# A change to a kernel

A Trainium2 kernel in raw Bass. Each change is traced through the code before it is run; then its result is given, and at the end why.

## The inputs

From the reference program:

~~~python
D_MODEL = 1024
BATCH = 1
SEQ = 512
DEPTH = 2
GRID_W = 64
CTX_LEN = 256
NORM_EPS = 1e-6
NA_HEADS = 8
NA_HEAD_DIM = 64
NA_WIDTH = NA_HEADS * NA_HEAD_DIM
NA_MAX_ROWS = 8
NA_COLS = 16
HY_WIDTH = D_MODEL - NA_WIDTH
HY_ORDER = 2
HY_SHORT = 3
HY_EMB = 33
HY_BANDS = (HY_EMB - 1) // 2
HY_FFN = 64
HY_MIN_DECAY = math.log(1e-2) / 1.5
HY_MAX_DECAY = math.log(1e-2) / 0.3
EVEN_IN = 3 * NA_WIDTH + (HY_ORDER + 1) * HY_WIDTH
RW_HEAD = 64
RW_HEADS = D_MODEL // RW_HEAD
RW_DECAY_LORA = 64
RW_AAA_LORA = 64
RW_GATE_LORA = 160
RW_GN_EPS = 64e-5
FFN_HIDDEN = -(-8 * D_MODEL // (3 * 256)) * 256
N_EVEN = (DEPTH + 1) // 2
N_ODD = DEPTH // 2
kernel_name = 'hybrid_natten_hyena_rwkv7_dit'
~~~

The reference program's inputs, by name, type and shape:

~~~text
x: float32 [1, 512, 1024]
c: float32 [1, 1024]
ctx: float32 [1, 256, 1024]
c_ctx: float32 [1024]
mod_w: float32 [2, 1024, 6144]
mod_b: float32 [2, 6144]
norm_g: float32 [2, 4, 1024]
ffn_w1: float32 [2, 1024, 2816]
ffn_w3: float32 [2, 1024, 2816]
ffn_w2: float32 [2, 2816, 1024]
mix_w_in: float32 [1, 1024, 3072]
mix_w_out: float32 [1, 1024, 1024]
na_rpb: float32 [1, 8, 15, 31]
hy_short_w: float32 [1, 3, 1536]
hy_short_b: float32 [1, 1536]
hy_pos_w1: float32 [1, 33, 64]
hy_pos_b1: float32 [1, 64]
hy_pos_w2: float32 [1, 64, 64]
hy_pos_b2: float32 [1, 64]
hy_pos_w3: float32 [1, 64, 2048]
hy_sin_freq: float32 [1, 64]
hy_skip: float32 [1, 2, 512]
rw_mu: float32 [1, 6, 1024]
rw_w_rkv: float32 [1, 3, 1024, 1024]
rw_w_o: float32 [1, 1024, 1024]
rw_w0: float32 [1, 2, 1024]
rw_w1: float32 [1, 2, 1024, 64]
rw_w2: float32 [1, 2, 64, 1024]
rw_a0: float32 [1, 2, 1024]
rw_a1: float32 [1, 2, 1024, 64]
rw_a2: float32 [1, 2, 64, 1024]
rw_g1: float32 [1, 1024, 160]
rw_g2: float32 [1, 160, 1024]
rw_k_k: float32 [1, 1024]
rw_k_a: float32 [1, 1024]
rw_r_k: float32 [1, 2, 16, 64]
rw_ln_w: float32 [1, 1024]
rw_ln_b: float32 [1, 1024]
~~~

## The kernel

This version passes the check below. Parts that the changes do not touch are left out, as marked.

~~~python
import concourse.bass as bass
from concourse import mybir
from contextlib import ExitStack
import numpy as np
import math
F32 = mybir.dt.float32
F32R = mybir.dt.float32r
ALU = mybir.AluOpType
ACT = mybir.ActivationFunctionType
AX_X = mybir.AxisListType.X
D = 1024
L = 512
C = 256
T = L + C
CT = D // 128
F = 2816
FT = F // 128
HALF = T // 2
# ... lines 19 to 27 left out
CH = 64
# ... lines 29 to 36 left out
def shape_constants():
    f4 = np.float32
# ... lines 39 to 51 left out
    for n in (L, C):
# ... lines 53 to 55 left out
        halves = np.concatenate([np.arange(0, n, 2), np.arange(1, n, 2)])
# ... lines 57 to 61 left out
    t["deltas"] = np.tile(np.abs(np.linspace(lo, hi, HW, dtype=f4))[None], (128, 1))
    s, q = np.arange(64)[:, None], np.arange(64)[None, :]
# ... lines 64 to 69 stand in the diff
    t["run"] = run
    t["ident2"] = np.tile(np.eye(64, dtype=f4), (2, 1))
    return t
def hybrid_dit_kernel(nc, a, out):
    ctx = ExitStack()
    with ctx:
        def sb(name, shape, dt=F32):
            return ctx.enter_context(nc.sbuf_tensor(name, shape, dt))
        def sem(name):
            return ctx.enter_context(nc.semaphore(name))
        PS = ctx.enter_context(nc.psum_tensor("PS", [128, 8, 512], F32))
        NROWS = (80, 96, 104, 80)
        PBASE = (0, 80, 176, 280)
# ... lines 83 to 86 left out
        with ExitStack() as places:
            ARENA = [places.enter_context(nc.sbuf_tensor(name, [128, n], F32)) for name, n in (
# ... lines 89 to 104 left out
        PC = sb("PC", [128, sum(NROWS)])
        modT = sb("modT", [128, 2, 48, 2])
        DER = sb("DER", [128, 2, 4, 2, 8])
        small = sb("small", [128, 64])
# ... lines 109 to 111 left out
        def carve(base, sizes):
            views, at = [], 0
            for n in sizes:
                views.append(base[:, at:at + n])
                at += n
            assert at <= base.shape[1], (at, base.shape)
            return views
# ... lines 119 to 123 left out
        SW_COL, SB_COL, SKIP_COL, MU_COL = (PBASE[2] + x for x in (0, 36, 48, 56))
        W0_COL, A0_COL, KK_COL, KA_COL, RK_COL, LNW_COL, LNB_COL = (PBASE[3] + x for x in (0, 16, 32, 40, 48, 64, 72))
        def halves(bank, n=T):
            if n == T:
                return PS[:, bank:bank + 2, 0:HALF]
            return PS[:, bank, 0:n]
        def as_halves(ap, n=T):
            return ap.rearrange("p (h t) -> p h t", h=2) if n == T else ap
# ... lines 132 to 173 left out
        def dense_load(sp, d, first=False):
# ... lines 175 to 222 left out
        def split_first_pe(pe, d, before, tiles_before, slots=2):
# ... lines 224 to 382 left out
        def norm_pe(pe, q, n, before, tiles=range(CT)):
# ... lines 384 to 563 left out
        def queries(tile, u):
            return tile[..., 128 * (u % 6):128 * (u % 6) + 128]
# ... lines 566 to 791 left out
        KR, ARG = carve(hyc[:, 240:1264], [HALF, HALF])
# ... lines 793 to 811 left out
            def done(self, ins, at):
                self.made += 1
                assert self[at] == self.made, at
                ins.then_inc(self.sem, 1)
# ... lines 816 to 1025 left out
            def turned(r, k, bank):
                act.wait_ge(HPE.sem, HPE[f"zt{r}.{k}"])
                HAC.done(nc.scalar.activation(ZTS[r % 2][:, k, :], PS[:, bank, 0:HW], ACT.Copy), f"zt{r}.{k}")
# ... lines 1029 to 1630 left out
        TC = 64
        NCH = T // TC
        NLAT = L // TC
        NX = NCH
        BK = 16
        NBLK = NX * 2 * (TC // BK)
        DEC0 = math.exp(-0.5)
        KDIR, RDIR, V0, V1, KK, KS, SG0, SU0, AA0, KT0, SG1, SU1, AA1, KT1, KM, ENDS, IDENT2, HONES = carve(
# ... lines 1639 to 1646 stand in the diff
        VD, SG, SU, AA, KT, KIN = (V0, V1), (SG0, SG1), (SU0, SU1), (AA0, AA1), (KT0, KT1), (KIN0, KIN1)
        ENDS = ENDS.rearrange("p (b e x) -> p b e x", b=2, e=2)
        RT = RT.rearrange("p (b e t) -> p b e t", b=2, e=2)
# ... lines 1650 to 1655 stand in the diff
        CD = CD.rearrange("p (e h w j t) -> p e h w j t", e=2, h=2, w=2, j=4)
        VTT = VTT.rearrange("p (j c) -> p j c", j=6)
        TOKB, TOKK = (x.rearrange("p (e j c) -> p e j c", e=2, j=6) for x in (TOKB, TOKK))
        XY = XY.rearrange("p (a h j t) -> p a h j t", a=5, h=2, j=6)
        MT, NE = (x.rearrange("p (e w j t) -> p e w j t", e=2, w=2, j=6) for x in (MT, NE))
        RSTEP = RSTEP.rearrange("p (w e j t) -> p w e j t", w=2, e=2, j=4)
        MK = MK.rearrange("p (e a t) -> p e a t", e=2, a=2)
        LV = LV.rearrange("p (e t) -> p e t", e=2)
        BLK, YB, PROD, XB = (x[0:NBLK, :] for x in (BLK, YB, PROD, XB))
# ... lines 1665 to 1671 stand in the diff
        x_back = sem("x_back")
        scan_in = sem("scan_in")
# ... lines 1674 to 1676 left out
        v_in = sem("v_in")
        lora2_in = sem("lora2_in")
        gate2_in = sem("gate2_in")
        cols_halved = sem("cols_halved")
        blk_out = sem("blk_out")
        blk_back = sem("blk_back")
# ... lines 1683 to 1688 stand in the diff
        act_done = sem("act_done")
        pool_done = sem("pool_done")
# ... lines 1691 to 1693 left out
        class Marks(dict):
# ... lines 1695 to 1702 left out
            def done(self, ins, name, n):
                self.made += 1
                assert self[name, n] == self.made, (name, n)
# ... lines 1706 to 1732 stand in the diff
        FRONT_FREE = {"l00": (AC, "t00"), "l01": (AC, "t01"), "l10": (AC, "t10"), "l11": (AC, "t11"),
                      "A_0": (DV, "mA_0"), "A_1": (DV, "mA_1"), "cg": (AC, "gt"), "KD_0": (DV, "mD_0"),
# ... lines 1735 to 1739 left out
        def front_bank(name, n):
            return 4 + 2 * (FRONT_TURN[name, n] % 2)
# ... lines 1742 to 1747 left out
        def here(n):
            return 0 <= n < CT
        def projections_sp(sp, scan):
# ... lines 1751 to 1763 left out
            for t in range(len(PROJECTIONS) - 6, len(PROJECTIONS)):
# ... lines 1765 to 1770 stand in the diff
            g2, g2s = (a["rw_g2"][0, r0:r1, :].rearrange("r (c d) -> c r d", d=128) for r0, r1 in ((0, 128), (128, GLORA)))
# ... lines 1772 to 1788 left out
            sp.dma_start(HONES, a["headones"]).then_inc(hones_in, 16)
# ... lines 1790 to 1795 stand in the diff
            sp.dma_start(RUN, a["run"]).then_inc(scan_in, 16)
            sp.dma_start(MK, a["grammask"]).then_inc(scan_in, 16)
# ... lines 1798 to 1801 left out
            for i, n, c in ROUNDS:
                if here(c) and c:
                    sp.wait_ge(pe_done, PEM["l11", n])
                    lora_of(c)
# ... lines 1806 to 1820 stand in the diff
                        sp.wait_ge(kept_out[slot], 16 * CT)
                    sp.wait_ge(slots_used, 4 * value.base + 3 * CT)
                if here(c) and c:
                    sp.wait_ge(dve_done, DV["accr", n])
                    keys_of(c)
                    queries_of(c)
                    sp.wait_ge(pe_done, PEM["tV", n])
# ... lines 1828 to 1830 left out
                if here(n):
                    if here(i):
                        sp.wait_ge(pe_done, PEM["cg", i])
                    sp.dma_start(G2S, g2[n]).then_inc(gate2_in, 16)
                    sp.dma_start(G2S2[0:GR, :], g2s[n]).then_inc(gate2_in, 16)
                    for k, src, mark in ((2, YB, "sub"), (0, XB, "turn")):
                        sp.wait_ge(pool_done, PO[mark, n])
                        sp.dma_start(inv_dram[k:k + 2].rearrange("e x p b s t -> (x p b) e (s t)"),
                                     src.rearrange("q (e n) -> q e n", e=2)).then_inc(inv16_out, 16)
                        if mark == "sub":
                            sp.dma_start(turned_dram.rearrange("e j p b s t -> (j p b) e (s t)"),
# ... lines 1842 to 1862 stand in the diff
                s = t % SLOTS
# ... lines 1864 to 1870 left out
        def scan_pool(pool):
            sub = Chain(pool, sub_step)
# ... lines 1873 to 1889 stand in the diff
                    at = BK * s + s + 1
                    coef = strided(BLK[:, at:at + 1], (back - at, 2), (0, rows), (1, cols))
# ... lines 1892 to 1902 left out
                pool.wait_ge(pool_done, PO["sub", n])
                PO.done(nc.gpsimd.tensor_copy(XB.rearrange("q (e s t) -> q e s t", e=2, s=BK),
                                              YB.rearrange("q (e s t) -> q e t s", e=2, s=BK)), "turn", n)
                for e in range(2):
# ... lines 1907 to 1914 stand in the diff
                if k >= 2:
                    was, m = FRONT_ORDER[k - 2]
                    by, mark = FRONT_FREE.get(was, (AC, was))
                    pe.wait_ge(by.sem, by[mark, m])
                    if was == "cg":
                        pe.wait_ge(dve_done, DV["bonus", m])
                else:
                    pe.wait_ge(kept_tile, 2 * CT)
                return front_bank(name, n)
# ... lines 1924 to 1947 left out
            def tokens(n, name, src):
                b = front(name, n)
                for k in range(6):
                    last = nc.tensor.transpose(PS[:, b + k // 3, 128 * (k % 3):128 * (k % 3) + 128],
                                               src[:, 128 * k:128 * k + 128], ident[:, :])
# ... lines 1953 to 1959 stand in the diff
                pe.wait_ge(pool_done, PO["off_1", i])
# ... lines 1961 to 1973 left out
            def sweep(i, k, e):
# ... lines 1975 to 1981 stand in the diff
                else:
                    pe.wait_ge(dve_done, DV[f"u{k - 1}_{e}", i])
                u = {1: XY[:, 2 + e], 2: UO[:, e], 3: UE[:, e]}[k]
                for j in range(6):
                    for h, p in HQ:
                        kr, orow = (H2[p], H2[p ^ h]) if k % 2 else (H2[p ^ h], H2[p])
# ... lines 1988 to 1991 left out
            def turned(n, e):
                name = f"kT_{e}"
                b = front(name, n)
                for j in range(6):
                    for h, q in HQ:
                        t = slice(128 * j + 64 * q, 128 * j + 64 * q + 64)
                        last = nc.tensor.matmul(PS[H2[q ^ h], b + h, 64 * j:64 * j + 64], KIN[e][H2[h], t], IDENT2[H2[h], :],
                                                start=True, stop=True)
                PEM.done(last, name, n)
# ... lines 2001 to 2013 left out
            def gram_keys(n, e):
                name = f"KD_{e}"
                b = front(name, n)
                for j in range(4):
                    for p, pr in enumerate(H2):
                        t = slice(128 * j + 64 * p, 128 * j + 64 * p + 64)
                        for h, hr in enumerate(H2):
                            last = nc.tensor.matmul(PS[pr, b + h, 128 * j:128 * j + 128], SU[e][hr, t],
                                                    beside(RT[hr, n % 2, e, t], KIN[e][hr, t]), start=True, stop=True)
                PEM.done(last, name, n)
# ... lines 2024 to 2034 left out
            def value_gram(n, e):
                name = f"BV_{e}"
                b = front(name, n)
                pe.wait_ge(dve_done, DV[f"mL_{e}", n])
                pe.wait_ge(act_done, AC["tV", n])
                for j in range(6):
                    for h, p in HQ:
                        last = nc.tensor.matmul(PS[H2[p ^ h], b + h, 64 * j:64 * j + 64], KM[H2[p], e, h, j, :],
                                                VTT[H2[p], j, H2[h]], start=True, stop=True)
                PEM.done(last, name, n)
# ... lines 2045 to 2099 left out
            def outputs_carried(i):
# ... lines 2101 to 2110 left out
            def turned_sums(bank, src, groups):
                for j in range(groups):
                    last = nc.tensor.matmul(PS[:, bank, 2 * j:2 * j + 2], src[:, 128 * j:128 * j + 128],
                                            HONES[:, 0:128:64], start=True, stop=True)
                return last
            def chain(i, n):
                for e in range(2):
                    now, was = order(e)[n], order(e)[n - 1]
                    if n > 1:
                        pe.wait_ge(dve_done, DV[f"st{e}_{n - 1}", i])
                    for hr in H2:
                        last = nc.tensor.matmul(PS[hr, e, 0:64], MT[hr, e, now % 2, now // 2, :],
                                                NE[hr, e, was % 2, was // 2, :], start=True, stop=True)
                    PEM.done(last, f"c{e}_{n}", i)
            for i, n, c in ROUNDS:
                if here(i):
                    coupling(i)
# ... lines 2128 to 2135 stand in the diff
                    pe.wait_ge(dve_done, DV["bt_0", n])
                    pe.wait_ge(act_done, AC["first_0", n])
                    gram(n, 0)
                if here(i):
                    sweep(i, 3, 1)
                    pe.wait_ge(dve_done, DV["u3_0", i])
                    pe.wait_ge(act_done, AC["bv_1", i])
                    solve(i, "oo_0", [(0, j) for j in range(4)])
                    pe.wait_ge(dve_done, DV["u3_1", i])
                    solve(i, "oo_1", [(1, j) for j in range(4)])
                if here(n):
                    pe.wait_ge(dve_done, DV["bt_1", n])
                    pe.wait_ge(act_done, AC["first_1", n])
                    gram(n, 1)
                    if n == 0:
# ... lines 2151 to 2161 stand in the diff
                    turned(n, 0)
                if here(i):
                    transition_rest(i)
                    states(i, 0)
                if here(i - 1):
                    b = front("vr", i - 1)
                    pe.wait_ge(act_done, AC["vwide", i - 1])
# ... lines 2169 to 2209 left out
                if here(n):
                    pe.wait_ge(dve_done, DV["kt_1", n])
# ... lines 2212 to 2225 stand in the diff
                    pe.wait_ge(act_done, AC["ksq", c])
                    PEM.done(turned_sums(b, KS, 6), "kk", c)
# ... lines 2228 to 2238 stand in the diff
                    for j in range(6):
                        last = nc.tensor.transpose(PS[:, b + j // 3, 128 * (j % 3):128 * (j % 3) + 128],
                                                   KS[:, 128 * j:128 * j + 128], ident[:, :])
# ... lines 2242 to 2247 stand in the diff
                if here(i):
                    pe.wait_ge(act_done, AC["ys", i])
                    PEM.done(nc.tensor.matmul(PS[:, 3, 0:L], HONES, YS, start=True, stop=True), "mean", i)
# ... lines 2251 to 2254 left out
        def scan_act(act):
            def tangent(n, e, k):
                act.wait_ge(pe_done, PEM[f"l{e}{k}", n])
                AC.done(nc.scalar.activation(as_halves((SG, AA)[k][e]), halves(front_bank(f"l{e}{k}", n)), ACT.Tanh,
                                             scale=0.5, bias=pcol((PW0, PA0)[k] + e, n)), f"t{e}{k}", n)
# ... lines 2260 to 2265 left out
            def ends(n, e):
                last = (TC - 1, 0)[e]
                act.wait_ge(act_done, AC[f"ep_{e}", n])
# ... lines 2269 to 2275 stand in the diff
                first = (0, TC - 1)[e]
                act.wait_ge(dve_done, DV["kmul", n])
                AC.done(nc.scalar.activation(chunked(KIN[e])[:, :, first:first + 1], chunked(KK)[:, :, first:first + 1],
                                             ACT.Copy), f"first_{e}", n)
            def coupled(i, name, dst):
                act.wait_ge(pe_done, PEM[name, i])
                b = back_bank(name)
                AC.done(nc.scalar.activation(dst, PS[:, b:b + 2, 0:HALF], ACT.Copy), name, i)
            def tokens(n, name, dst):
                act.wait_ge(pe_done, PEM[name, n])
                AC.done(nc.scalar.activation(dst.rearrange("p (g k) c -> p g k c", g=2),
                                             halves(front_bank(name, n)).rearrange("p g (k c) -> p g k c", k=3), ACT.Copy),
                        name, n)
            def turned(n, e):
                act.wait_ge(pe_done, PEM[f"kT_{e}", n])
                AC.done(nc.scalar.activation(KINT[:, e].rearrange("p h j t -> p h (j t)"), paired(front_bank(f"kT_{e}", n)),
                                             ACT.Copy), f"kT_{e}", n)
            def paired(b):
                return PS[:, b:b + 2, 0:HALF]
            def solved(i, name, dst, src):
# ... lines 2296 to 2304 stand in the diff
                if here(i):
                    coupled(i, "tx", TX.rearrange("p e j t -> p e (j t)"))
# ... lines 2307 to 2321 left out
                if here(i):
# ... lines 2323 to 2328 stand in the diff
                    ends(n, 1)
                    if n == 0:
                        yield
                if here(i):
# ... lines 2333 to 2335 left out
                    b = back_bank("oo_2")
# ... lines 2337 to 2351 stand in the diff
                if here(i):
                    act.wait_ge(pe_done, PEM["cg", i])
                    if i:
                        act.wait_ge(dve_done, DV["z", i - 1])
                    AC.done(nc.scalar.activation(GTS, PS[:, front_bank("cg", i) + 1, 0:L], ACT.Copy), "gt", i)
                if i == CT - 1:
                    act.wait_ge(pe_done, PEM["n_1", i])
                    for k in range(CT - 1):
                        nc.scalar.activation(ZH[:, k, :], Z[:, k, :], ACT.Copy).then_inc(input_hi, 1)
                if here(n):
                    turned(n, 1)
                    tokens(n, "tV", VTT)
                    tokens(n, "tB_0", TOKB[:, 0])
# ... lines 2365 to 2371 stand in the diff
                        act.wait_ge(dve_done, DV["ba_1", n])
                    AC.done(nc.scalar.activation(KK, KDIR, ACT.Copy, scale=pcol(PKK, c)), "kc", c)
                    act.wait_ge(act_done, AC["kc", c])
# ... lines 2375 to 2380 stand in the diff
                if here(c):
                    act.wait_ge(dve_done, DV["krec", c])
# ... lines 2383 to 2396 left out
                if here(i):
                    act.wait_ge(dve_done, DV["cen", i])
# ... lines 2399 to 2402 left out
        def scan_dve(v):
            v.wait_ge(gains_ready, NMOD)
# ... lines 2405 to 2410 stand in the diff
                v.wait_ge(dve_done, DV[name, n])
            def banked(b):
                return PS[:, b:b + 2, 0:HALF].rearrange("p h (j t) -> p h j t", t=TC)
            def sweep(i, k, e):
# ... lines 2415 to 2421 stand in the diff
                b = back_bank(name)
# ... lines 2423 to 2429 stand in the diff
            def keys(n, e):
                chunked = lambda x: x.rearrange("p (j t) -> p j t", t=TC)
                v.wait_ge(act_done, AC[f"ep_{e}", n])
                now, before = ((slice(1, TC), slice(0, TC - 1)), (slice(0, TC - 1), slice(1, TC)))[e]
                DV.done(nc.vector.tensor_tensor(chunked(KIN[e])[:, :, now], chunked(KK)[:, :, now],
# ... lines 2435 to 2444 stand in the diff
                DV.done(nc.vector.tensor_tensor(RT[:, n % 2, e, :], RDIR, SG[e][:, 0:L], ALU.mult), f"rt_{e}", n)
            def direct(n, e):
                DV.done(nc.vector.tensor_tensor(KT[e], KT[e], KDIR, ALU.mult), f"kd_{e}", n)
            def decayed(n, e):
                after(f"kd_{e}", n)
                DV.done(nc.vector.tensor_tensor(SU[e], KT[e], SU[e], ALU.mult), f"kt_{e}", n)
# ... lines 2451 to 2483 left out
            def transition_rest(i):
                v.wait_ge(pe_done, PEM["mr_2", i])
                b = back_bank("mr_2")
                for e in range(2):
                    DV.done(nc.vector.tensor_tensor(MT[:, e, :, 4:6, :], banked(b)[:, :, 2 * e:2 * e + 2, :],
                                                    IDENT2.unsqueeze(1).unsqueeze(1).broadcast_to([128, 2, 2, TC]), ALU.add),
                            f"m5_{e}", i)
            def states(i, e):
                v.wait_ge(pe_done, PEM[f"n_{e}", i])
                ends = ENDS[:, i % 2, e, :].rearrange("p (j w) -> p w j", w=2).unsqueeze(3).broadcast_to([128, 2, 6, TC])
                DV.done(nc.vector.tensor_tensor(NE[:, e], banked(back_bank(f"n_{e}")), ends, ALU.mult), f"n_{e}", i)
            def steps(i, *which):
                for k in which:
                    for e in range(2):
                        now = order(e)[k]
                        v.wait_ge(pe_done, PEM[f"c{e}_{k}", i])
                        at = NE[:, e, now % 2, now // 2, :]
                        DV.done(nc.vector.scalar_tensor_tensor(at, PS[:, e, 0:64], ENDS[:, i % 2, e, now:now + 1], at,
                                                               ALU.mult, ALU.add), f"st{e}_{k}", i)
            for i, n, c in ROUNDS:
# ... lines 2504 to 2509 stand in the diff
                    sweep(i, 1, 0)
# ... lines 2511 to 2531 left out
                if here(i - 1):
                    v.wait_ge(act_done, AC["groot", i - 1])
                    DV.done(nc.vector.reciprocal(VROOT, VROOT), "rec", i - 1)
# ... lines 2535 to 2540 stand in the diff
                                                           ALU.mult, ALU.mult), "f1", i - 1)
                    after("f1", i - 1)
                    DV.done(nc.vector.scalar_tensor_tensor(YS, YS, pcol(PLB, i - 1), EB, ALU.add, ALU.add), "f2", i - 1)
                    after("f2", i - 1)
                    v.wait_ge(act_done, AC["gt", i - 1])
                    DV.done(nc.vector.tensor_tensor(Z[:, i - 1, :], YS, GTS, ALU.mult), "z", i - 1)
                if here(n):
# ... lines 2548 to 2577 stand in the diff
                    steps(i, 3, 4, 5, 6)
                if here(n):
# ... lines 2580 to 2593 stand in the diff
                    for k in range(CT - 1):
# ... lines 2595 to 2609 stand in the diff
        inproj.done = IN_TILES
# ... lines 2611 to 2778 left out
    at = np.where(inside, key[:, None] - col[:, :, None] + WIN - 1, 2 * WIN - 1)
# ... lines 2780 to 2815 left out
~~~

## The check

Each version is built for the chip and then run in the instruction-level simulator with its race detector on. The run must end, and the outputs must be finite and agree with the reference within bounds. A version can fail by a data race, a semaphore race, a deadlock, NaN or inf, wrong values, a read of memory that it has not written, or a refusal by the build. The simulator fills memory that was never written with NaN and refuses most reads of bytes that still belong to an earlier tile. The race detector takes semaphore waits and drains, with what follows from them, as order. Queue order serves between TensorE's matmuls and transposes, except in the row-tile case below; on another engine it does not order a compute instruction's write after an earlier compute instruction's read, whatever the distance. It also counts as data races, when nothing orders them, two engines on one PSUM bank and 32-partition quadrant, reads included; two matmuls from different row tiles of one tiling mode into one bank and quadrant; and two Pool instructions in which different Q7 cores both read or both write the same 16 partitions, the cores being counted from each operand's start partition. A wait on an engine's compute instruction covers its earlier compute instructions. Most reads of SBUF or PSUM bytes last written under another tensor's name are refused, padding included.

## Change 1, to the kernel above

~~~diff
--- before.py
+++ after.py
@@ -64,6 +64,7 @@
     gram = np.stack([s < q, s <= q, s > q, s >= q], 1).reshape(64, 2, 2, 64)
     t["grammask"] = np.tile(gram, (2, 1, 1, 1)).astype(f4)
     apart = np.stack([gram[:, 0, 0] & (s // 16 != q // 16), gram[:, 1, 0] & (s // 16 != q // 16)], 1)
+    t["rowblock"] = np.tile((s // 16 == np.arange(4)[None]).astype(f4), (2, 1))
     t["blockmask"] = np.tile(apart, (2, 1, 1)).astype(f4)
     run = np.ones((128, T), f4)
     run[:, ::64] = 0.0
@@ -1639,8 +1640,8 @@
             ARENA[0], [T, L, T, T, T, T, T, T, T, T, T, T, T, T, 2 * T, 48, 64, 128])
         RT, KIN0, KIN1, ACC, AM, CD, VTT, TOKB = carve(ARENA[2], [4 * L, T, T, 2 * L, 4 * T, 2 * 2 * L, T, 2 * T])
         TOKK, KINT, BVT, XY, OOS, NE = carve(ARENA[3], [2 * T, 2 * T, 2 * T, 5 * T, 5 * T, 2 * T])
-        KROOT, VROOT, KA1, W2S, A2S, BLK, YB, PROD, XB, LV, RSTEP, G2S, G2S2, MT, UO = carve(
-            ARENA[5], [2 * NCH // 2, L // TC, CT, 128, 128, 512, 512, 512, 512, 2 * TC, 2 * L, 128, 128, 2 * T, 2 * T])
+        KROOT, VROOT, KA1, ROWB, W2S, A2S, BLK, YB, PROD, XB, LV, RSTEP, G2S, G2S2, MT, UO = carve(
+            ARENA[5], [2 * NCH // 2, L // TC, CT, 4, 128, 128, 512, 512, 512, 512, 2 * TC, 2 * L, 128, 128, 2 * T, 2 * T])
         MK, RUN, YS, FIN = carve(EXTRA, [4 * TC, T, L, L])
         EB, GTS = carve(hyc, [L, L])
         Z = Yf[:, 0:CT * L].rearrange("p (c t) -> p c t", c=CT)
@@ -1650,6 +1651,7 @@
         ACC = ACC.rearrange("p (b t) -> p b t", b=2)
         AM = AM.rearrange("p (b e h j t) -> p b e h j t", b=2, e=2, h=2, j=6)
         OO, TL, TX, UE = OOS[:, 0:4 * T], OOS[:, 0:2 * T], OOS[:, 2 * T:3 * T], OOS[:, 3 * T:5 * T]
+        XC, YC = (UE[:, k * 2 * NX * BK:(k + 1) * 2 * NX * BK].rearrange("p (x t) -> p x t", t=BK) for k in range(2))
         OO = OO.rearrange("p (e h j o t) -> p e h j o t", e=2, h=2, j=6, o=2)
         KM, KINT, BVT, TL, UE, UO = (x.rearrange("p (e h j t) -> p e h j t", e=2, h=2, j=6) for x in (KM, KINT, BVT, TL, UE, UO))
         TX = TX.rearrange("p (e j t) -> p e j t", e=2, j=6)
@@ -1665,7 +1667,8 @@
         PW0, PA0, PKK, PKA, PRK, PLW, PLB = 0, 2, 4, 5, 6, 8, 9
         x_keep = nc.dram_tensor("x_keep", (128, CT, L), F32, kind="Internal").ap()
         vkr_dram = nc.dram_tensor("vkr_dram", (3, CT, 128, T), F32, kind="Internal").ap()
-        blk_dram = nc.dram_tensor("blk_dram", (2, NX, 2, 4, BK, BK), F32, kind="Internal").ap()
+        GAP = TC * TC + TC
+        gram_dram = nc.dram_tensor("gram_dram", (2, NX, 2, GAP), F32, kind="Internal").ap()
         inv_dram = nc.dram_tensor("inv_dram", (4, NX, 2, 4, BK, BK), F32, kind="Internal").ap()
         turned_dram = nc.dram_tensor("turned_dram", (2, NX // 2, 2, 4, BK, BK), F32, kind="Internal").ap()
         x_kept = sem("x_kept")
@@ -1683,6 +1686,7 @@
         inv16_out = sem("inv16_out")
         x0_in = sem("x0_in")
         y0_in = sem("y0_in")
+        yt_in = sem("yt_in")
         sub_step = sem("sub_step")
         pe_done = sem("pe_done")
         dve_done = sem("dve_done")
@@ -1706,27 +1710,27 @@
                 ins.then_inc(self.sem, 1)
         CHAIN = range(1, NCH - 1)
         PEM = Marks(pe_done, (
-            (0, "ta tx tb u1_0 BV_0 u1_1 u2_0 BV_1 u2_1 u3_0"), (1, "A_0"), (0, "u3_1 oo_0 oo_1"), (1, "A_1"), (0, "oo_2"),
-            (-1, "var"), (0, "mr_0 mr_1"), (1, "kT_0"), (0, "mr_2 n_0"), (-1, "vr"), (0, "cg"), (1, "kT_1"), (0, "n_1 yt"),
+            (0, "ta tx tb u1_0 BV_0 u1_1 BV_1 u2_0"), (-1, "var"), (0, "u2_1 u3_0"), (1, "A_0"), (0, "u3_1 oo_0 oo_1"),
+            (1, "A_1"), (0, "oo_2 mr_0 mr_1"), (1, "kT_0"), (0, "mr_2 n_0"), (-1, "vr"), (0, "cg"), (1, "kT_1"), (0, "n_1 yt"),
             (0, "c0_1 c1_1"), (1, "tV"), (0, "c0_2 c1_2"), (1, "tB_0"), (0, "c0_3 c1_3"), (1, "tB_1"), (0, "c0_4 c1_4"),
-            (1, "tK_0"), (0, "c0_5 c1_5"), (1, "KD_0"), (0, "c0_6 c1_6"), (1, "tK_1"), (0, "c0_7 c1_7"), (1, "CK_0"),
-            (0, "c0_8 c1_8"), (1, "KD_1"), (0, "c0_9 c1_9"), (2, "kk"), (0, "c0_10 c1_10"), (1, "CK_1"), (0, "ys"),
-            (2, "kr l00 l10"), (0, "mean"), (2, "l01 l11")))
+            (1, "tK_0"), (0, "c0_5 c1_5"), (1, "KD_0"), (0, "c0_6 c1_6"), (1, "tK_1"), (0, "c0_7 c1_7"), (2, "kk"),
+            (0, "c0_8 c1_8"), (1, "CK_0"), (0, "c0_9 c1_9"), (1, "KD_1"), (0, "c0_10 c1_10"), (2, "kr"), (1, "CK_1"),
+            (0, "ys"), (2, "l00 l10"), (0, "mean"), (2, "l01 l11")))
         DV = Marks(dve_done, (
-            (1, "scan_0 scan_1 kin_0"), (0, "u1_0"), (1, "ba_0"), (0, "u1_1 u2_0"), (1, "bt_0"), (0, "u2_1"), (1, "kin_1"),
-            (0, "u3_0"), (1, "ba_1"), (0, "u3_1"), (1, "bt_1 mA_0 mA_1"), (-1, "rec"),
-            (0, "m_0 r_0 m_1 r_1"), (-1, "f1 f2 z"), (1, "rt_0 kd_0"), (0, "m5_0 m5_1"), (1, "kt_0 rt_1"), (0, "n_0 bonus"),
-            (1, "kd_1 kt_1"), (0, "n_1 st0_1 st1_1"), (1, "acc_1"), (0, "st0_2 st1_2"), (1, "accr"),
+            (1, "scan_0 scan_1"), (0, "yx"), (1, "kin_0"), (0, "u1_0"), (1, "ba_0"), (0, "u1_1 u2_0"), (1, "bt_0"), (0, "u2_1"),
+            (1, "kin_1"), (0, "u3_0"), (1, "ba_1"), (0, "u3_1"), (1, "bt_1 mA_0 mA_1"), (-1, "rec"),
+            (0, "m_0 r_0 m_1 r_1 m5_0 m5_1 n_0"), (-1, "f1 f2 z"), (1, "rt_0 kd_0"), (0, "bonus"), (1, "kt_0"), (0, "n_1"),
+            (1, "rt_1 kd_1"), (0, "st0_1 st1_1"), (1, "kt_1"), (0, "st0_2 st1_2"), (1, "acc_1 accr"),
             (0, "st0_3 st1_3 st0_4 st1_4 st0_5 st1_5 st0_6 st1_6"), (1, "mK_0 mD_0"), (0, "st0_7 st1_7 st0_8 st1_8"),
-            (1, "mC_0 mL_0"), (0, "st0_9 st1_9"), (1, "mK_1 mD_1"), (0, "st0_10 st1_10"), (1, "mC_1 mL_1"),
-            (2, "kmax krec kmul"), (0, "cen")))
+            (2, "kmax krec"), (0, "st0_9 st1_9"), (1, "mC_0 mL_0"), (0, "st0_10 st1_10"), (1, "mK_1 mD_1"),
+            (2, "kmul"), (1, "mC_1 mL_1"), (0, "cen")))
         AC = Marks(act_done, (
-            (0, "ta"), (1, "ep_0"), (0, "tx"), (1, "en_0"), (0, "tb"), (1, "first_0 rate_0"), (0, "bv_0"),
-            (1, "ep_1 en_1 rate_1"), (0, "bv_1"), (1, "first_1 ends_0 ends_1"),
-            (0, "oo_0 oo_1 oo_2"), (-1, "groot"), (1, "kT_0"), (-1, "vwide"), (1, "acc_0"), (0, "gt"),
-            (1, "kT_1 tV tB_0 tB_1 tK_0 tK_1"), (2, "kc ksq"),
+            (0, "xx ta"), (1, "ep_0"), (0, "tx"), (1, "en_0"), (0, "tb"), (1, "first_0 rate_0"), (0, "bv_0"),
+            (1, "ep_1 en_1 rate_1"), (0, "bv_1"), (-1, "groot"), (1, "first_1 ends_0 ends_1"),
+            (0, "oo_0 oo_1 oo_2"), (-1, "vwide"), (1, "kT_0 acc_0"), (0, "gt"),
+            (1, "kT_1 tV tB_0 tB_1 tK_0"), (2, "kc ksq"), (1, "tK_1"),
             (2, "kroot kwide"), (0, "ys"), (2, "t00 t10"), (0, "sq"), (2, "t01 t11")))
-        PO = Marks(pool_done, ((1, "s00 s10 s01 s11 sub turn off_0 off_1"),))
+        PO = Marks(pool_done, ((1, "s00 s10 sub turn off_0 off_1"),))
         FRONT = ("l00 l10 l01 l11 A_0 A_1 cg kT_0 kT_1 tV tB_0 tB_1 tK_0 KD_0 tK_1 CK_0 KD_1 CK_1 kk BV_0 BV_1 kr var vr").split()
         FRONT_TURN = {at: k for k, at in enumerate([at for at in PEM if at[0] in FRONT])}
         FRONT_ORDER = list(FRONT_TURN)
@@ -1765,6 +1769,8 @@
                 keep(t)
                 if t in (18, 20):
                     next(scan)
+        H2 = [slice(0, 64), slice(64, 128)]
+        HQ = [(h, q) for q in range(2) for h in range(2)]
         PB = [(p, b) for p in range(2) for b in range(TC // BK)]
         def scan_sp(sp):
             w2, a2 = (a[name][0].rearrange("e r (c d) -> c (e r) d", d=128) for name in ("rw_w2", "rw_a2"))
@@ -1790,6 +1796,7 @@
             lora_of(0)
             sp.dma_start(IDENT2, a["ident2"]).then_inc(scan_in, 16)
             sp.dma_start(LV, a["blockmask"]).then_inc(scan_in, 16)
+            sp.dma_start(ROWB, a["rowblock"]).then_inc(scan_in, 16)
             yield
             sp.wait_ge(kept_out[0], 16 * 6)
             sp.wait_ge(kept_out[1], 16 * 5)
@@ -1806,15 +1813,14 @@
                 if here(n):
                     for e in range(2):
                         sp.wait_ge(dve_done, DV[f"mA_{e}", n])
-                        blocks = AM[:, n % 2, e].rearrange("p h j t -> p (h j) t")
                         for p in range(2):
-                            for b in range(4):
-                                at = 64 * p + BK * b
-                                sp.dma_start(blk_dram[e, :, p, b].rearrange("x s t -> s x t"),
-                                             blocks[at:at + BK, :, BK * b:BK * b + BK]).then_inc(blk_out, 16)
-                    sp.wait_ge(blk_out, 256 * n + 256)
-                    sp.dma_start(BLK.rearrange("q (e n) -> q e n", e=2),
-                                 blk_dram.rearrange("e x p b s t -> (x p b) e (s t)")).then_inc(blk_back, 16)
+                            sp.dma_start(gram_dram[e, :, p, 0:TC * TC].rearrange("x (s t) -> s x t", t=TC),
+                                         AM[H2[p], n % 2, e].rearrange("p h j t -> p (h j) t")).then_inc(blk_out, 16)
+                    for e in range(2):
+                        sp.wait_ge(blk_out, 64 * n + 32 * (e + 1))
+                        diagonal = bass.AP(gram_dram.tensor, gram_dram[e].offset, [[BK * TC + BK, NBLK], [TC, BK], [1, BK]])
+                        sp.dma_start(BLK[:, BK * BK * e:BK * BK * (e + 1)].rearrange("q (s t) -> q s t", t=BK),
+                                     diagonal).then_inc(blk_back, 16)
                 if n == 0:
                     yield
                     for slot in range(3):
@@ -1842,21 +1848,15 @@
                                          src[NBLK // 2:NBLK, :].rearrange("q (e n) -> q e n", e=2)).then_inc(inv16_out, 16)
                     sp.wait_ge(inv16_out, 48 * n + 48)
                     if here(i):
-                        sp.wait_ge(pe_done, PEM["tb", i])
-                    for p, b in PB:
-                        sp.dma_start(XY[64 * p + BK * b:64 * p + BK * b + BK, 0:2, :, :, BK * b:BK * b + BK]
-                                     .rearrange("s a h j t -> s (a h j) t"),
-                                     inv_dram[0:2, :, p, b].rearrange("a x s t -> s (a x) t")).then_inc(x0_in, 16)
+                        sp.wait_ge(pe_done, PEM["yt", i])
+                    for k, dst, landed in ((0, XC, x0_in), (2, YC, y0_in)):
+                        sp.dma_start(dst, inv_dram[k:k + 2].rearrange("a x p b s t -> (p b s) (a x) t")).then_inc(landed, 16)
                     if here(i):
                         sp.wait_ge(dve_done, DV["u3_1", i])
                     for p, b in PB:
-                        sp.dma_start(XY[64 * p + BK * b:64 * p + BK * b + BK, 2:4, :, :, BK * b:BK * b + BK]
-                                     .rearrange("s a h j t -> s (a h j) t"),
-                                     inv_dram[2:4, :, p, b].rearrange("a x s t -> s (a x) t")).then_inc(y0_in, 16)
-                    for p, b in PB:
                         at = 64 * (1 - p) + BK * b
                         sp.dma_start(XY[at:at + BK, 4, :, :, BK * b:BK * b + BK].rearrange("s e j t -> s (e j) t"),
-                                     turned_dram[:, :, p, b].rearrange("e j s t -> s (e j) t")).then_inc(y0_in, 16)
+                                     turned_dram[:, :, p, b].rearrange("e j s t -> s (e j) t")).then_inc(yt_in, 16)
             sp.wait_ge(pe_done, PEM["ys", CT - 1])
         def projections_pool(pool, scan):
             for t in range(len(PROJECTIONS)):
@@ -1873,17 +1873,17 @@
             for _, n, _ in ROUNDS:
                 if not here(n):
                     continue
-                for k, xs in enumerate((SG, AA)):
-                    for e, x in enumerate(xs):
-                        pool.wait_ge(act_done, AC[f"t{e}{k}", n])
-                        PO.done(nc.gpsimd.tensor_scalar(x, x, 0.5, 0.5, ALU.mult, ALU.add), f"s{e}{k}", n)
-                    if n == 0:
-                        yield
+                for e, x in enumerate(SG):
+                    pool.wait_ge(act_done, AC[f"t{e}0", n])
+                    PO.done(nc.gpsimd.tensor_scalar(x, x, 0.5, 0.5, ALU.mult, ALU.add), f"s{e}0", n)
+                if n == 0:
+                    yield
+                    yield
                 if n:
                     pool.wait_ge(inv16_out, 48 * n)
                 sub.link(nc.gpsimd.memset(YB, 0.0))
                 sub.link(nc.gpsimd.memset(strided(YB, (256, 2), (BK + 1, BK)), 1.0))
-                pool.wait_ge(blk_back, 16 * n + 16)
+                pool.wait_ge(blk_back, 32 * n + 32)
                 for s in range(BK - 1):
                     m, back = BK - 1 - s, 256 + BK * (BK - 1 - s)
                     rows, cols = s + 1, BK - 1 - s
@@ -1907,8 +1907,6 @@
                     PO.done(nc.gpsimd.tensor_tensor(AM[:, n % 2, e], AM[:, n % 2, e],
                                                     LV[:, e:e + 1, :].unsqueeze(1).broadcast_to([128, 2, 6, TC]), ALU.mult),
                             f"off_{e}", n)
-        H2 = [slice(0, 64), slice(64, 128)]
-        HQ = [(h, q) for q in range(2) for h in range(2)]
         def scan_pe(pe):
             def front(name, n):
                 k = FRONT_TURN[name, n]
@@ -1953,7 +1951,7 @@
                 PEM.done(last, name, n)
             def coupling(i):
                 b = back("ta", i)
-                pe.wait_ge(x0_in, 128 * i + 128)
+                pe.wait_ge(act_done, AC["xx", i])
                 pe.wait_ge(pool_done, PO["off_0", i])
                 coupled(i, b, 0, "ta")
                 b = back("tx", i)
@@ -1975,7 +1973,7 @@
                 name = f"u{k}_{e}"
                 b = back(name, i)
                 if k == 1:
-                    pe.wait_ge(y0_in, 256 * i + 256)
+                    pe.wait_ge(dve_done, DV["yx", i])
                     pe.wait_ge(act_done, AC["tx", i])
                     if e:
                         pe.wait_ge(act_done, AC["tb", i])
@@ -2128,8 +2126,13 @@
                     sweep(i, 1, 0)
                     value_gram(i, 0)
                     sweep(i, 1, 1)
+                    value_gram(i, 1)
                     sweep(i, 2, 0)
-                    value_gram(i, 1)
+                if here(i - 1):
+                    b = front("var", i - 1)
+                    pe.wait_ge(act_done, AC["sq", i - 1])
+                    PEM.done(turned_sums(b, FIN, 4), "var", i - 1)
+                if here(i):
                     sweep(i, 2, 1)
                     sweep(i, 3, 0)
                 if here(n):
@@ -2151,11 +2154,6 @@
                         yield
                 if here(i):
                     solve(i, "oo_2", [(e, j) for e in range(2) for j in (4, 5)])
-                if here(i - 1):
-                    b = front("var", i - 1)
-                    pe.wait_ge(act_done, AC["sq", i - 1])
-                    PEM.done(turned_sums(b, FIN, 4), "var", i - 1)
-                if here(i):
                     transition(i, 0)
                     transition(i, 1)
                 if here(n):
@@ -2212,14 +2210,6 @@
                     tokens(n, "tK_1", SU[1])
                 if here(i):
                     chain(i, 7)
-                if here(n):
-                    gram_rest(n, 0)
-                if here(i):
-                    chain(i, 8)
-                if here(n):
-                    gram_keys(n, 1)
-                if here(i):
-                    chain(i, 9)
                 if here(c):
                     b = front("kk", c)
                     pe.wait_ge(hones_in, 16)
@@ -2228,11 +2218,15 @@
                     if c == 0:
                         yield
                 if here(i):
+                    chain(i, 8)
+                if here(n):
+                    gram_rest(n, 0)
+                if here(i):
+                    chain(i, 9)
+                if here(n):
+                    gram_keys(n, 1)
+                if here(i):
                     chain(i, 10)
-                if here(n):
-                    gram_rest(n, 1)
-                if here(i):
-                    outputs_carried(i)
                 if here(c):
                     b = front("kr", c)
                     pe.wait_ge(act_done, AC["kwide", c])
@@ -2242,6 +2236,11 @@
                     PEM.done(last, "kr", c)
                     if c == 0:
                         yield
+                if here(n):
+                    gram_rest(n, 1)
+                if here(i):
+                    outputs_carried(i)
+                if here(c):
                     lora(c, 0)
                     if c == 0:
                         yield
@@ -2269,7 +2268,7 @@
                 AC.done(nc.scalar.activation(ENDS[:, n % 2, e, :].unsqueeze(2), chunked(SG[e])[:, :, last:last + 1], ACT.Copy),
                         f"ends_{e}", n)
             def rate(n, e):
-                act.wait_ge(pool_done, PO[f"s{e}1", n])
+                act.wait_ge(act_done, AC[f"t{e}1", n])
                 AC.done(nc.scalar.activation(KT[e], AA[e], ACT.Identity, scale=pcol(PKA, n), bias=KA1[:, n:n + 1]),
                         f"rate_{e}", n)
             def first_keys(n, e):
@@ -2296,9 +2295,14 @@
                 act.wait_ge(pe_done, PEM[name, i])
                 AC.done(nc.scalar.activation(dst, src, ACT.Copy, scale=-1.0), name, i)
             flat = OO.rearrange("p e h j o t -> p e h (j o t)")
-            act.wait_ge(cols_halved, 2)
+            act.wait_ge(cols_halved, 3)
             for i, n, c in ROUNDS:
                 if here(i):
+                    act.wait_ge(x0_in, 16 * i + 16)
+                    for b in range(4):
+                        last = nc.scalar.activation(XY[:, 0:2, :, :, BK * b:BK * b + BK].rearrange("p a h j t -> p (a h j) t"),
+                                                    XC, ACT.Copy, scale=ROWB[:, b:b + 1])
+                    AC.done(last, "xx", i)
                     coupled(i, "ta", TL[:, 0].rearrange("p h j t -> p h (j t)"))
                 if here(n):
                     rising(n, 0)
@@ -2323,6 +2327,10 @@
                     act.wait_ge(pe_done, PEM["BV_1", i])
                     AC.done(nc.scalar.activation(BVT[:, 1].rearrange("p h j t -> p h (j t)"),
                                                  paired(front_bank("BV_1", i)), ACT.Copy), "bv_1", i)
+                if here(i - 1):
+                    act.wait_ge(pe_done, PEM["var", i - 1])
+                    AC.done(nc.scalar.activation(VROOT, PS[:, front_bank("var", i - 1), 0:8], ACT.Sqrt, scale=1.0 / CH,
+                                                 bias=small[:, 3:4]), "groot", i - 1)
                 if here(n):
                     first_keys(n, 1)
                     ends(n, 0)
@@ -2337,15 +2345,11 @@
                     solved(i, "oo_2", flat[:, :, :, 512:768],
                            PS[:, b:b + 2, :].rearrange("p h (e x) -> p e h x", e=2))
                 if here(i - 1):
-                    act.wait_ge(pe_done, PEM["var", i - 1])
-                    AC.done(nc.scalar.activation(VROOT, PS[:, front_bank("var", i - 1), 0:8], ACT.Sqrt, scale=1.0 / CH,
-                                                 bias=small[:, 3:4]), "groot", i - 1)
-                if here(n):
-                    turned(n, 0)
-                if here(i - 1):
                     act.wait_ge(dve_done, DV["rec", i - 1])
                     AC.done(nc.scalar.activation(FIN.rearrange("p (k t) -> p k t", t=TC),
                                                  VROOT.unsqueeze(2).broadcast_to([128, 8, TC]), ACT.Copy), "vwide", i - 1)
+                if here(n):
+                    turned(n, 0)
                 if here(n):
                     act.wait_ge(dve_done, DV["kd_0", n])
                     AC.done(nc.scalar.activation(ACC[:, n % 2, :], KT[0][:, 0:L], ACT.Copy, scale=pcol(PRK, n)), "acc_0", n)
@@ -2365,7 +2369,6 @@
                     tokens(n, "tB_1", TOKB[:, 1])
                 if here(n):
                     tokens(n, "tK_0", TOKK[:, 0])
-                    tokens(n, "tK_1", TOKK[:, 1])
                 if here(c):
                     act.wait_ge(keys_in, 16 * c + 16)
                     if c:
@@ -2375,6 +2378,8 @@
                     AC.done(nc.scalar.activation(KS, KK, ACT.Square), "ksq", c)
                     if c == 0:
                         yield
+                if here(n):
+                    tokens(n, "tK_1", TOKK[:, 1])
                 if here(c):
                     act.wait_ge(pe_done, PEM["kk", c])
                     AC.done(nc.scalar.activation(KROOT, PS[:, front_bank("kk", c), 0:12], ACT.Sqrt), "kroot", c)
@@ -2405,6 +2410,9 @@
             nc.vector.tensor_scalar(PC[:, W0_COL:W0_COL + 32], PC[:, W0_COL:W0_COL + 32], 0.5, None, ALU.mult)\
               .then_inc(cols_halved, 1)
             v.wait_ge(input_split, SPLIT_MIX + 3 * CT)
+            nc.vector.tensor_scalar(PC[:, KA_COL:KA_COL + CT], PC[:, KA_COL:KA_COL + CT], 0.5, None, ALU.mult)\
+              .then_inc(cols_halved, 1)
+            v.wait_ge(cols_halved, 2)
             nc.vector.tensor_scalar(KA1, PC[:, KA_COL:KA_COL + CT], -1.0, 1.0, ALU.mult, ALU.add).then_inc(cols_halved, 1)
             v.wait_ge(x_kept, 16)
             def after(name, n):
@@ -2415,7 +2423,7 @@
                 name = f"u{k}_{e}"
                 v.wait_ge(pe_done, PEM[name, i])
                 if k == 1:
-                    v.wait_ge(y0_in, 256 * i + 256)
+                    v.wait_ge(yt_in, 128 * i + 128)
                 first = XY[:, 2 + e, 0, 0, 0:1]
                 other = XY[:, 4, e, 0, 0:1] if k % 2 else XY[:, 2 + e, 1, 0, 0:1]
                 dst = (UE if k == 2 else UO)[:, e].rearrange("p h j t -> p h (j t)")
@@ -2423,7 +2431,7 @@
                 DV.done(nc.vector.tensor_tensor(dst, strided(first, (other.offset - first.offset, 2), (1, HALF)),
                                                 PS[:, b:b + 2, 0:HALF], ALU.subtract), name, i)
             def sums(n, e):
-                v.wait_ge(scan_in, 16 * 4)
+                v.wait_ge(scan_in, 16 * 5)
                 v.wait_ge(pool_done, PO[f"s{e}0", n])
                 flip = (lambda x: x) if e == 0 else (lambda x: x[:, ::-1])
                 DV.done(nc.vector.tensor_tensor_scan(flip(SU[e]), RUN, flip(SG[e]), 0.0, ALU.mult, ALU.add), f"scan_{e}", n)
@@ -2435,10 +2443,10 @@
                                                 chunked(SG[e])[:, :, before], ALU.mult), f"kin_{e}", n)
             def based(n, e):
                 v.wait_ge(act_done, AC[f"rate_{e}", n])
-                DV.done(nc.vector.tensor_tensor(AA[e], KK, AA[e], ALU.mult), f"ba_{e}", n)
+                DV.done(nc.vector.scalar_tensor_tensor(AA[e], AA[e], 1.0, KK, ALU.add, ALU.mult), f"ba_{e}", n)
             def removed(n, e):
                 after(f"ba_{e}", n)
-                DV.done(nc.vector.tensor_tensor(AA[e], AA[e], SU[e], ALU.mult), f"bt_{e}", n)
+                DV.done(nc.vector.scalar_tensor_tensor(AA[e], AA[e], 0.5, SU[e], ALU.mult, ALU.mult), f"bt_{e}", n)
             def queries(n, e):
                 v.wait_ge(slots_used, 4 * value.base + 3 * CT)
                 v.wait_ge(queries_in, 16 * n + 16)
@@ -2504,6 +2512,13 @@
                 if here(n):
                     sums(n, 0)
                     sums(n, 1)
+                if here(i):
+                    v.wait_ge(y0_in, 16 * i + 16)
+                    for b in range(4):
+                        last = nc.vector.tensor_scalar(XY[:, 2:4, :, :, BK * b:BK * b + BK].rearrange("p a h j t -> p (a h j) t"),
+                                                       YC, ROWB[:, b:b + 1], None, ALU.mult)
+                    DV.done(last, "yx", i)
+                if here(n):
                     after("kmul", n)
                     keys(n, 0)
                 if here(i):
@@ -2535,6 +2550,8 @@
                 if here(i):
                     transition(i, 0)
                     transition(i, 1)
+                    transition_rest(i)
+                    states(i, 0)
                 if here(i - 1):
                     v.wait_ge(pe_done, PEM["vr", i - 1])
                     DV.done(nc.vector.scalar_tensor_tensor(YS, YS, pcol(PLW, i - 1), PS[:, front_bank("vr", i - 1), 0:L],
@@ -2548,30 +2565,28 @@
                     queries(n, 0)
                     direct(n, 0)
                 if here(i):
-                    transition_rest(i)
-                if here(n):
-                    decayed(n, 0)
-                    queries(n, 1)
-                if here(i):
-                    states(i, 0)
                     v.wait_ge(pe_done, PEM["cg", i])
                     DV.done(nc.vector.tensor_tensor(EB, PS[:, front_bank("cg", i), 0:L], VD[i % 2][:, 0:L], ALU.mult),
                             "bonus", i)
                 if here(n):
+                    decayed(n, 0)
+                if here(i):
+                    states(i, 1)
+                if here(n):
+                    queries(n, 1)
                     direct(n, 1)
-                    decayed(n, 1)
-                if here(i):
-                    states(i, 1)
+                if here(i):
                     after("n_1", i)
                     steps(i, 1)
+                if here(n):
+                    decayed(n, 1)
+                if here(i):
+                    steps(i, 2)
                 if here(n):
                     v.wait_ge(act_done, AC["acc_0", n])
                     acc = ACC[:, n % 2, :]
                     DV.done(nc.vector.scalar_tensor_tensor(acc, KT[1][:, 0:L], pcol(PRK + 1, n), acc, ALU.mult, ALU.add),
                             "acc_1", n)
-                if here(i):
-                    steps(i, 2)
-                if here(n):
                     after("acc_1", n)
                     DV.done(nc.vector.tensor_tensor(acc, acc, RDIR, ALU.mult), "accr", n)
                 if here(i):
@@ -2580,14 +2595,23 @@
                     mask_keys(n, 0)
                 if here(i):
                     steps(i, 7, 8)
+                if here(c):
+                    v.wait_ge(act_done, AC["kroot", c])
+                    DV.done(nc.vector.tensor_scalar(KROOT, KROOT, 1e-12, None, ALU.max), "kmax", c)
+                    after("kmax", c)
+                    DV.done(nc.vector.reciprocal(KROOT, KROOT), "krec", c)
+                if here(i):
+                    steps(i, 9)
                 if here(n):
                     mask_rest(n, 0)
                 if here(i):
-                    steps(i, 9)
+                    steps(i, 10)
                 if here(n):
                     mask_keys(n, 1)
-                if here(i):
-                    steps(i, 10)
+                if here(c):
+                    v.wait_ge(pe_done, PEM["kr", c])
+                    DV.done(nc.vector.tensor_tensor(as_halves(KK), as_halves(KK), halves(front_bank("kr", c)), ALU.mult),
+                            "kmul", c)
                 if here(n):
                     mask_rest(n, 1)
                 if i == CT - 1:
@@ -2595,15 +2619,6 @@
                         v.wait_ge(input_hi, SPLIT_MIXOUT + k + 1)
                         nc.vector.tensor_tensor(ZL[:, k, :], Z[:, k, :], ZH[:, k, :].bitcast(F32), ALU.subtract)\
                           .then_inc(input_split, 1)
-                if here(c):
-                    v.wait_ge(act_done, AC["kroot", c])
-                    DV.done(nc.vector.tensor_scalar(KROOT, KROOT, 1e-12, None, ALU.max), "kmax", c)
-                    after("kmax", c)
-                    DV.done(nc.vector.reciprocal(KROOT, KROOT), "krec", c)
-                if here(c):
-                    v.wait_ge(pe_done, PEM["kr", c])
-                    DV.done(nc.vector.tensor_tensor(as_halves(KK), as_halves(KK), halves(front_bank("kr", c)), ALU.mult),
-                            "kmul", c)
                 if here(i):
                     v.wait_ge(pe_done, PEM["mean", i])
                     DV.done(nc.vector.scalar_tensor_tensor(YS, PS[:, 3, 0:L], -1.0 / CH, YS, ALU.mult, ALU.add), "cen", i)
~~~

### Trace

1. Hunks in order.
- Constants: `rowblock`, 128×4, is 1 where `s // 16 == b`.
- ARENA[5] gains `ROWB`, 4 words.
- `XC`, `YC`: words 0:384 and 384:768 of `UE`, shape [128,24,16].
- `blk_dram` becomes `gram_dram` (2,12,2,4160).
- New semaphore `yt_in`.
- PEM, DV, AC reordered; `yx` and `xx` added; `s01`, `s11` dropped from PO.
- `H2`, `HQ` move up.
- SP loads `ROWB` on `scan_in`.
- SP stores AM in 4 DMAs on `blk_out`, reads diagonals in 2 on `blk_back`.
- SP fills `XC` (`x0_in`), `YC` (`y0_in`); turned blocks move to `yt_in`.
- Pool stops rescaling `AA`; waits `blk_back` 32n+32.
- PE waits `xx`, `yx`; `BV_1`, `var`, `kk`, `kr` move.
- ACT: `rate` waits on the tanh, `cols_halved` 3, `xx` copies; `groot`, `vwide`, `tK_1` move.
- DVE halves the `KA` columns, waits `yt_in` and `scan_in` 80, rewrites `ba`, `bt`, adds `yx`, reorders.

2. Do the mark tables match issue order, as `assert self[name, n] == self.made` demands? PE prints `BV_1`, `u2_0`, `var`, `u2_1`, `u3_0`, and later chain 7, `kk`, chain 8, `gram_rest(n, 0)`, chain 9, `gram_keys(n, 1)`, chain 10, `kr`, `gram_rest(n, 1)`, `outputs_carried`, `lora(c, 0)`. DVE prints `n_0`, `f1 f2 z`, `rt_0 kd_0`, `bonus`, `kt_0`, `n_1`, `rt_1 kd_1`, step 1, `kt_1`, step 2, `acc_1 accr`, then steps 7-8, `kmax krec`, 9, 10, `kmul`. ACT prints `bv_1`, `groot`, `first_1`, `vwide`, `kT_0`, `tK_0`, `kc ksq`, `tK_1`, `kroot`. Every printed sequence equals its table.

3. Space. ARENA[5] sums to 12+8+8+4+256+2048+128+1024+256+1536+1536 = 6816 words, 4 more than before. The arena's size is left out, so the `carve` assertion cannot be evaluated.

4. Does the diagonal pattern stay on written bytes? `GAP` = 4096+64 = 4160 = 4×1040, and `BK * TC + BK` = 1040. Row q = 8x+4p+b starts at 1040q = 4160(2x+p)+1040b. Element (s,t) lies at 1040b+64s+t = 64(16b+s)+(16b+t), the diagonal block. At b=3, s=t=15 that is 3120+960+15 = 4095, so the 64 gap words are never read. The 96 rows equal `NBLK`. Store shapes are [64,12,64] on both sides, and both DMAs touch only DRAM and SBUF.

5. What meets the `blk_out` waits? The first loop runs fully before the second: for e in 0,1 it waits `DV[f"mA_{e}", n]` and issues two stores, each `.then_inc(blk_out, 16)`. No wait on `blk_out` lies between the e=0 pair and the e=1 pair. The second loop then executes `sp.wait_ge(blk_out, 64 * n + 32 * (e + 1))`.
- n=0: four stores are issued, total 64; the waits are 32 and 64.
- n=3: the base is 192; the waits are 224 and 256.
- n=7: the base is 448; the waits are 480 and 512.
The e=1 wait is the full count. Is the e=0 wait tied to the e=0 pair? The Trainium skill, "DMA: Bandwidth & Descriptors", states that completion is not FIFO per issuing engine. It also warns that two DMAs in flight on one semaphore can fill a partial count with the later one's increments. So 32 can be reached by any two stores, or by parts of all four. The wait on `mA_1` orders the issue of the e=1 stores after a DVE instruction and says nothing about the e=0 stores landing. The old code waited `256 * n + 256`, the whole of 16 stores. The new intermediate wait is one that different increments can meet, already at n=0.

6. The consequence: the read of `gram_dram[0]` behind that wait is not tied to the two stores that write it. The ambiguous wait comes first in SP's stream, and the unordered read comes after it.

7. Does anything fail before step 5? `cols_halved` gets three printed DVE increments. `v.wait_ge(cols_halved, 2)` stands before the third is issued, so only the two halvings meet it, and ACT waits the full 3. `scan_in` has five printed loads (`IDENT2`, `LV`, `ROWB`, `RUN`, `MK`) against `16 * 5`; any other waits on it are left out. `rate` reads `AA[e]` after `act.wait_ge(act_done, AC[f"t{e}1", n])`, and `based` overwrites it after waiting `rate_{e}`. No printed line fails earlier.

8. Values. With t the tanh, the old a was (t+1)/2. `rate` gives t·ka/2 + 1 − ka/2 = 1 + ka(a−1), as before. `ba` then `bt` give (t+1)·KK·0.5·SU = a·KK·SU. The arithmetic agrees.

9. `XC`, `YC`, `ROWB`. The source `(p b s) (a x) t` is [128,24,16]; strides 1024, 256 and 16 merge. One DMA a round makes `16 * i + 16` a full count; eight turned DMAs make `128 * i + 128` full on `yt_in`. ACT reads `ROWB` after `x0_in`, which follows `inv16_out`, Pool's `sub`, `blk_back`, `mA` and DVE's `scan_in` wait. The four copies on each engine write disjoint 16-column strips of `XY`. All operands are in SBUF, and the scalars are [128,1] fp32 from partition 0.

10. Reuse of those bytes. `u2_0` writes `UE[:, 0]` over `XC` and `YC`. It waits PE's `u2_0`, which follows PE's waits on `xx` and `yx`, so both reads are done. `XC` and `YC` also overlay the last quarter of `OO`; the refill waits `PEM["yt", i]`, and whether `outputs_carried` reads `OO` later is left out. `yx` overwrites `XY[:, 2:4]` after `y0_in`, hence after `yt`, which PE issues after `pe.wait_ge(dve_done, DV["u3_1", i])`; that wait closes the same-engine write after read.

11. `blk_back`. Two reads a round against `32 * n + 32` give 32, 128 at n=3 and 256 at n=7, all full counts. The second read follows the full `blk_out` count, so Pool's `off` writes to `AM` follow all four stores. SP waits `PO["sub", n]` before the next round rewrites `gram_dram` and `BLK`.

12. Removed Pool block: its waits on `t01` and `t11` go with it; `t{e}1` is now waited by ACT itself. Moved PE work takes banks through `front`, which waits on the consumer two turns back. `var` is released by `groot`, now just after `bv_1`, which keeps pace with PE's new order. These moves mostly act in rounds with `here(i)`, later than step 5.

13. Weighing. The wait for 32 on `blk_out` with four stores outstanding exists on every schedule, in the first round with n=0, so it ranks first. The unordered read of `gram_dram[0]` depends on it and ranks second. The arena size is not printed and decides nothing. The check should stop on a semaphore race at `sp.wait_ge(blk_out, 64 * n + 32 * (e + 1))` with n=0, e=0.

Verdict before the run: it fails with a semaphore race (chance of passing: 6 in 100).

### Result

The version failed with a semaphore race.

~~~text
SemaphoreRace: SP (I-478) waits for semaphore $199 blk_out >= 32, which can be met by SP (I-472) (incremented it to 16), SP (I-473) (incremented it to 32) and also by SP (I-475) (incremented it to 48), SP (I-476) (incremented it to 64): on hardware the wait may pass after either.
~~~

## Trying a fix

Step 5 found this: SP's wait for `blk_out` >= 32 is the n=0, e=0 case, counted on by I-472 and I-473 but also reachable through I-475 and I-476. A repair must wait for the full 64 before either diagonal read.

~~~diff
--- before.py
+++ after.py
@@ -1817,6 +1817,6 @@
                             sp.dma_start(gram_dram[e, :, p, 0:TC * TC].rearrange("x (s t) -> s x t", t=TC),
                                          AM[H2[p], n % 2, e].rearrange("p h j t -> p (h j) t")).then_inc(blk_out, 16)
+                    sp.wait_ge(blk_out, 64 * n + 64)
                     for e in range(2):
-                        sp.wait_ge(blk_out, 64 * n + 32 * (e + 1))
                         diagonal = bass.AP(gram_dram.tensor, gram_dram[e].offset, [[BK * TC + BK, NBLK], [TC, BK], [1, BK]])
                         sp.dma_start(BLK[:, BK * BK * e:BK * BK * (e + 1)].rearrange("q (s t) -> q s t", t=BK),
~~~

All four stores of a round must land before either read, and no later store is issued before that wait, so nothing else can meet `64 * n + 64`. The reads keep two increments of `blk_back` against `32 * n + 32`, and no space changes. The patch brings no new count beyond this one. The risk is a second fault that the first hid: a left-out wait on `scan_in`, a left-out reader of `OO`, or an order among the moved marks. Chance of passing: 72 in 100.

The patched version passed the check.

The run confirms that one full wait, 64 at n=0, removes the race; the patched version was not run on a chip. It cures the fault but orders more than needed: the read of `gram_dram[0]` now also waits for the e=1 stores, so that overlap is given up. The sentence before the patch that a repair "must wait for the full 64 before either diagonal read" is false: with one semaphore per `e`, each read could wait for its own `32 * n + 32`.

## Why change 1 failed

The rule comes from the Trainium skill, "DMA: Bandwidth & Descriptors": DMA completion is not FIFO per issuing engine, so a count below the total in flight on a semaphore does not prove which data landed, unless the increments it leaves out are ordered after those it counts. Before the change `sp.wait_ge(blk_out, 256 * n + 256)`, the whole of 16 stores, protected the read. By that page a chip could be harmed too: `BLK` could receive stale words of `gram_dram[0]` (not run).

The trace in hindsight. Step 5 decided it, and its other counts hold: 224 and 256 at n=3, 480 and 512 at n=7. The patched version keeps the `carve` of 6816 words, so step 3's doubt about space is settled. It also keeps the refill of `XC` and `YC` behind `PEM["yt", i]`, which settles step 10's doubt for the simulator's check only. Steps 2, 3, 7, 9, 10 and 12 rested partly on left-out lines: unprinted issue order, the arena size, other `scan_in` waits, the chain through `mA`, readers of `OO`, and the rest of `FRONT_FREE`.

To carry over. When one wait on a group of DMAs is split into staged waits, count the DMAs already issued on that semaphore at each wait. A threshold below their total does not say which DMAs landed, unless the increments it leaves out are ordered after those it counts. So give each group its own semaphore, issue the later group only after the wait on the earlier one, or wait for the full total.
